# A change to a kernel

A Trainium2 kernel in raw Bass. Each change is traced through the code before it is run; then its result is given, and at the end why.

## The inputs

From the reference program:

~~~python
D_MODEL = 1024
BATCH = 1
SEQ = 256
DEPTH = 2
N_MIXERS = 2
D_FF = 2816
NORM_EPS = 1e-6
N_NORMS = 6
MACARON_WEIGHT = 0.5
GLA_HEADS = 4
GLA_DK = D_MODEL // 2
GLA_DV = D_MODEL
GLA_HK = GLA_DK // GLA_HEADS
GLA_HV = GLA_DV // GLA_HEADS
GLA_RANK = 16
GLA_GATE_NORMALIZER = 16.0
GLA_CHUNK = 64
GLA_IN = 2 * GLA_DK + 2 * GLA_DV + GLA_RANK
SSD_EXPAND = 2
SSD_DI = SSD_EXPAND * D_MODEL
SSD_HEADDIM = 64
SSD_HEADS = SSD_DI // SSD_HEADDIM
SSD_STATE = 128
SSD_GROUPS = 8
SSD_HPG = SSD_HEADS // SSD_GROUPS
SSD_CONV = 4
SSD_CHUNK = 64
SSD_CONV_DIM = SSD_DI + 2 * SSD_GROUPS * SSD_STATE
SSD_IN = SSD_DI + SSD_CONV_DIM + SSD_HEADS
kernel_name = 'hybrid_gla_ssd_macaron_sandwich'
_drawn_inputs = setup_inputs
def setup_inputs(seed: int = 0) -> dict:
    key = jax.random.key(seed)
    ks = jax.random.split(key, 20)
    f32 = jnp.float32
    n_gla = (DEPTH + 1) // 2
    n_ssd = DEPTH // 2
    def nrm(k, shape, scale):
        return jax.random.normal(k, shape, f32) * scale
    x = nrm(ks[0], (BATCH, SEQ, D_MODEL), 1.0)
    ffn_w_gate = nrm(ks[1], (DEPTH, 2, D_MODEL, D_FF), D_MODEL ** -0.5)
    ffn_w_up = nrm(ks[2], (DEPTH, 2, D_MODEL, D_FF), D_MODEL ** -0.5)
    ffn_w_down = nrm(ks[3], (DEPTH, 2, D_FF, D_MODEL), D_FF ** -0.5)
    norm_gain = 1.0 + nrm(ks[4], (DEPTH, N_NORMS, D_MODEL), 0.05)
    gla_w_in = nrm(ks[5], (n_gla, D_MODEL, GLA_IN), D_MODEL ** -0.5)
    gla_w_gk2 = nrm(ks[6], (n_gla, GLA_RANK, GLA_DK), GLA_RANK ** -0.5)
    gla_b_gk = nrm(ks[7], (n_gla, GLA_DK), 0.1)
    gla_norm = 1.0 + nrm(ks[8], (n_gla, GLA_DV), 0.05)
    gla_w_out = nrm(ks[9], (n_gla, GLA_DV, D_MODEL), GLA_DV ** -0.5)
    ssd_w_in = nrm(ks[10], (n_ssd, D_MODEL, SSD_IN), D_MODEL ** -0.5)
    ssd_conv_w = nrm(ks[11], (n_ssd, SSD_CONV, SSD_CONV_DIM), SSD_CONV ** -0.5)
    ssd_conv_b = nrm(ks[12], (n_ssd, SSD_CONV_DIM), 0.05)
    dt0 = jnp.exp(jax.random.uniform(ks[13], (n_ssd, SSD_HEADS), f32, math.log(1e-3), math.log(0.1)))
    ssd_dt_bias = dt0 + jnp.log(-jnp.expm1(-dt0))
    ssd_A_log = jnp.log(jax.random.uniform(ks[14], (n_ssd, SSD_HEADS), f32, 1.0, 16.0))
    ssd_D = 1.0 + nrm(ks[15], (n_ssd, SSD_HEADS), 0.1)
    ssd_norm = 1.0 + nrm(ks[16], (n_ssd, SSD_DI), 0.05)
    ssd_w_out = nrm(ks[17], (n_ssd, SSD_DI, D_MODEL), SSD_DI ** -0.5)
    return {'x': x, 'ffn_w_gate': ffn_w_gate, 'ffn_w_up': ffn_w_up, 'ffn_w_down': ffn_w_down,
            'norm_gain': norm_gain, 'gla_w_in': gla_w_in, 'gla_w_gk2': gla_w_gk2, 'gla_b_gk': gla_b_gk,
            'gla_norm': gla_norm, 'gla_w_out': gla_w_out, 'ssd_w_in': ssd_w_in, 'ssd_conv_w': ssd_conv_w,
            'ssd_conv_b': ssd_conv_b, 'ssd_dt_bias': ssd_dt_bias, 'ssd_A_log': ssd_A_log, 'ssd_D': ssd_D,
            'ssd_norm': ssd_norm, 'ssd_w_out': ssd_w_out}
def setup_inputs(seed=0):
    import zlib
    import numpy as np
    out = dict(_drawn_inputs(seed))
    spreads = {}
    factors = {}
    for name, (base, spread) in spreads.items():
        noise = np.random.default_rng([zlib.crc32(name.encode()), seed]).standard_normal(out[name].shape)
        drawn = base * np.exp(spread * noise) if base else spread * noise
        out[name] = __import__('jax').numpy.asarray(drawn.astype(out[name].dtype))
    for name, factor in factors.items():
        out[name] = (out[name] * factor).astype(out[name].dtype)
    return out
~~~

## The kernel

This version passes the check below. Parts that the changes do not touch are left out, as marked.

~~~python
from contextlib import ExitStack
import concourse.bass as bass
from concourse import mybir
ALU = mybir.AluOpType
ACT = mybir.ActivationFunctionType
F32 = mybir.dt.float32
F32R = mybir.dt.float32r
I32 = mybir.dt.int32
P = 128
T = 256
NT = T // P
D = 1024
# ... lines 13 to 16 left out
NF = D_FF // UW
EPS = 1e-6
CH = 64
HPG = 4
HD = 64
GLA_H = 4
GLA_RANK = 16
SSD_G = 8
SSD_H = 32
DI = 2048
CONV = 4
MAGIC = float(0x5F3759DF)
NEVER = -1.0e30
SLOT_P1, SLOT_P2, SLOT_P3, SLOT_O = 0, 1, 2, 3
# ... lines 31 to 37 stand in the diff
GROUP_COLS = HPG * T
PHASES = [("ffn", 0, 0), ("gla", 0, 0), ("ffn", 0, 1), ("ffn", 1, 0), ("ssd", 0, 0), ("ffn", 1, 1)]
NPH = len(PHASES)
# ... lines 41 to 46 left out
def out_unit(g, n, n0):
    if isinstance(g, int) and g == n - 1:
        return SLOT_P3, n + n0[SLOT_P3]
    return SLOT_O, g + n0[SLOT_O]
def used_before(phase, slot):
    return sum(uses_in(PHASES[q][0], slot) for q in range(phase))
# ... lines 53 to 62 left out
def gate_units_before(phase):
    return hidden_before(phase) + sum(PHASES[q][0] in PAIRED for q in range(phase))
# ... lines 65 to 70 left out
def pipeline(eng, n, body):
    body(0, True, False, False)
    body(1, True, True, False)
# ... lines 74 to 81 stand in the diff
    def __call__(self, ins):
        self.start(ins)
        self.wait()
    def start(self, ins):
        self.k += 1
        ins.then_inc(self.sem, 1)
    def wait(self):
        self.eng.wait_ge(self.sem, self.base + self.k)
    def body(self, i, start, per):
        self.before = self.base + self.k
        self.base, self.k = i * per + (self.before - start * per), 0
# ... lines 93 to 95 left out
def trunk(nc, x, ffn_w_gate, ffn_w_up, ffn_w_down, norm_gain, gla_w_in, gla_w_gk2, gla_b_gk,
          gla_norm, gla_w_out, ssd_w_in, ssd_conv_w, ssd_conv_b, ssd_dt_bias, ssd_A_log, ssd_D,
          ssd_norm, ssd_w_out, out):
    with ExitStack() as ctx:
        def sb(name, shape, dt=F32):
            return ctx.enter_context(nc.sbuf_tensor(name, shape, dt))
        def sem(name):
            return ctx.enter_context(nc.semaphore(name))
# ... lines 104 to 107 left out
        hT = sb("hT", [P, 2, 2, 2, T], F32R)
        exps = sb("exps", [P, SSD_G * GROUP_COLS])
# ... lines 110 to 114 left out
        fm = sb("fm", [P, 4, T])
        xdt = sb("xdt", [P, NT, 256])
        xw = sb("xw", [P, NT, 256])
        dx = sb("dx", [P, NT, 256])
        wm = sb("wm", [P, NT, HPG, P])
        zf = sb("zf", [P, NT, 256])
        zs = sb("zs", [P, NT, 256])
        vs = sb("vs", [P, NT, 256])
        yn = sb("yn", [P, NT, 256])
        dtw = sb("dtw", [P, KD, SSD_H])
        sw = sb("sw", [P, KD, 2, SSD_H], F32R)
        ident = sb("ident", [P, P])
        tri = sb("tri", [P, P])
        ones = sb("ones", [P, P])
        zr = sb("zr", [P, P], F32R)
        pcol = sb("pcol", [P, 2, P])
        xtok = scr[:, 0, 0:512].rearrange("p (t n) -> p t n", t=NT)
        st = scr[:, 0, 512:1280].rearrange("p (c n) -> p c n", c=3)
        bcb = scr[:, 0, 1280:1664]
# ... lines 134 to 139 left out
        cs_rows = nc.dram_tensor("cs_rows", (SSD_H, T), F32, kind="Internal").ap()
        hb = sb("hb", [P, 3, SSD_H])
        dtv = sb("dtv", [P, 8, NT, SSD_H])
        edl = sb("edl", [P, 4, SSD_H])
        sm = sb("sm", [P, 48])
        ps = ctx.enter_context(nc.psum_tensor("ps", [P, 8, 512], F32))
# ... lines 146 to 152 stand in the diff
            [sm[:, o + t:o + t + 1] for t in range(NT)] for o in (4, 6, 10, 12, 32, 34, 36, 38, 40, 42, 44))
        R, R2 = sm[:, 42:44], sm[:, 46:48]
        GAINED = scr[:, 1, D:2 * D], scr[:, 0, D:2 * D]
        DT, DA, CS, CSL, WST, CDEC, TA, TB = range(8)
        NEG = DA
        A, B, C, E = 4, 5, 6, 7
# ... lines 159 to 162 left out
        tile_mm = [sem(f"tile_mm{s}") for s in range(4)]
# ... lines 164 to 187 left out
        cs_copied, cs_stored, cs_causal, decay_done = (sem(n) for n in ("cs_copied", "cs_stored", "cs_causal", "decay_done"))
        cs_loaded = [sem(f"cs_loaded{g}") for g in range(SSD_G)]
        p1_out, p2_out, p3_out = sem("p1_out"), sem("p2_out"), sem("p3_out")
        conv_step, feat_done = sem("conv_step"), sem("feat_done")
        tok_T, tok_out, tok_mul = sem("tok_T"), sem("tok_out"), sem("tok_mul")
        e_mm, e_out, w_done = sem("e_mm"), sem("e_out"), sem("w_done")
        upd_mm, state_done = sem("upd_mm"), sem("state_done")
        in_mm, off_mm = sem("in_mm"), sem("off_mm")
# ... lines 196 to 201 stand in the diff
        @block.sync
        def _(sp):
# ... lines 204 to 376 left out
                def heads(ap, n):
                    return ap.rearrange("p t (h o) -> p t h o", o=1).broadcast_to([P, n, HPG, HD])
                def by_head(buf):
                    return buf[:, :, :].rearrange("p t (h d) -> p t h d", h=HPG)
# ... lines 381 to 413 left out
        def _(act):
            def hi(slot, count):
                act.wait_ge(loaded[slot], (count + 1) * 32)
                if not (isinstance(count, int) and count == 0):
                    act.wait_ge(tile_mm[slot], count * 2)
                act.activation(ws[:, slot, 0, :], raw[:, slot, :], ACT.Copy).then_inc(hi_done[slot], 1)
# ... lines 420 to 533 left out
                def body(u, down, par, early):
                    unit = u + units
                    hi(*down)
                    for q in range(3 if early else 2):
                        gate_up_hi(unit + 1, q)
                    for t in range(NT):
                        gate(unit, t, A)
                    hT_high(u + hiddens, 0, par)
                    hT_high(u + hiddens, 1, par)
                    for q in range(3 if early else 2, NQ):
                        gate_up_hi(unit + 1, q)
# ... lines 545 to 617 left out
            def ssd_start(n0):
# ... lines 619 to 636 left out
                for c in range(4):
                    act.wait_ge(conv_step, 12 if c > 1 else 6)
                    tile = c if c < 2 else 8 * c
                    act.activation(fm[:, c, :], ca[:, c, :], ACT.Silu, bias=pcol[:, 1, tile:tile + 1]).then_inc(feat_done, 1)
                tiles_out(SLOT_P3, n0[SLOT_P3], C, [zf[:, t, :] for t in range(2)], p3_out)
            def mixer(ph, kind, n):
                G = groups_before(kind)
# ... lines 644 to 653 stand in the diff
                                act.wait_ge(y_done, g - 1)
                            else:
                                act.wait_ge(y_out, 2 * (g - 1 + G))
                        act.wait_ge(p3_out if ssd else p2_out, 2 * (g - 1 + G) + 2)
                        act.activation(zs[:, :, :], zf[:, :, :], ACT.Silu).then_inc(zs_done, 1)
# ... lines 659 to 664 left out
                    def transposed(bank):
                        act.wait_ge(yT_mm, g - 2 + G + 1)
                        par = 0 if scan else 1
                        for j in range(2):
                            act.activation(hT[:, par, j, 0, :], ps[:, bank, j * T:(j + 1) * T], ACT.Copy,
                                           scale=pcol[:, 1, bass.ds(2 * g + (gain0 - 4 + j), 1)]).then_inc(yT_hi, 1)
# ... lines 671 to 681 left out
                    if proj:
                        hi(SLOT_P3, g + n0[SLOT_P3])
                        if ssd:
                            features_out(SLOT_P2, g + n0[SLOT_P2], g, 2, p2_out)
                        else:
                            tiles_out(SLOT_P2, g + n0[SLOT_P2], A, [zf[:, c, :] for c in range(2)], p2_out, RPRE)
# ... lines 688 to 699 stand in the diff
                        decays(g)
                    def feature(c):
                        act.wait_ge(conv_step, 12 * g + (12 if c > 1 else 6))
                        tile = 2 * g + c if c < 2 else g + 8 * c
                        act.activation(fm[:, c, :], ca[:, c, :], ACT.Silu,
                                       bias=pcol[:, 1, bass.ds(tile, 1)]).then_inc(feat_done, 1)
# ... lines 706 to 712 left out
                    if scan:
                        act.wait_ge(off_mm, g - 1 + G + 1)
                    if proj and ssd:
                        feature(3)
                    if scan:
                        if ssd:
                            act.wait_ge(y_done, g)
# ... lines 720 to 729 stand in the diff
            boundary(0)
            for ph, (kind, layer, which) in enumerate(PHASES):
                if kind == "ffn":
# ... lines 733 to 741 left out
        def _(dve):
            step = Links(dve, dve_step)
            def lo(slot, count):
                dve.wait_ge(hi_done[slot], count + 1)
                low_part(slot, slice(0, UNIT)).then_inc(lo_done[slot], 1)
# ... lines 747 to 762 left out
            def newton(y, mh, a, last):
                step(dve.scalar_tensor_tensor(out=a, in0=y, scalar=mh, in1=y, op0=ALU.mult, op1=ALU.mult))
                last(dve.scalar_tensor_tensor(out=y, in0=a, scalar=1.5, in1=y, op0=ALU.add, op1=ALU.mult))
# ... lines 766 to 808 left out
            def gate_up_lo(unit, q):
                dve.wait_ge(gu_hi, unit * 4 + (q + 1))
                c = slice(q * QW, (q + 1) * QW)
                dve.tensor_tensor(ws[:, 0:2, 1, c], raw[:, 0:2, c], ws[:, 0:2, 0, c].bitcast(F32),
                                  ALU.subtract).then_inc(gu_lo, 1)
# ... lines 814 to 822 left out
            def boundary(b):
# ... lines 824 to 841 left out
                if mixed:
# ... lines 843 to 852 left out
                    dve.tensor_tensor(sw[:, :, 1, 0:SSD_H], dtw[:, :, :], sw[:, :, 0, 0:SSD_H].bitcast(F32),
                                      ALU.subtract).then_inc(small_lo, 1)
                    x_low(b, 1, range(KD))
                    lo(SLOT_P2, used_before(b, SLOT_P2))
# ... lines 857 to 862 stand in the diff
                    x_low(b, 0, range(KD // 2, KD // 2 + 2))
                x_update(b, 1, 0)
                if b < NPH:
# ... lines 866 to 871 left out
            def ffn(ph):
# ... lines 873 to 972 left out
            def convolution(g, c0):
                for k in range(CONV - 1):
                    for j in range(2):
                        c = c0 + j
                        tile = 2 * g + c if c < 2 else g + 8 * c
                        src, tap = feat[:, c, k:k + T], pcol[:, 0, bass.ds(tile + 32 * k, 1)]
                        if k > 0:
                            dve.wait_ge(conv_step, 12 * g + (3 * c0 + 2 * k + j - 1))
                        dve.scalar_tensor_tensor(out=ca[:, c, :], in0=src, scalar=tap, in1=ca[:, c, :],
                                                 op0=ALU.mult, op1=ALU.add).then_inc(conv_step, 1)
# ... lines 983 to 1018 left out
            def mixer(ph, kind, n):
                G = groups_before(kind)
                n0 = first_use(ph)
                ssd = kind == "ssd"
                gain0 = GS0 if ssd else GG0
                def by_head(ap):
# ... lines 1025 to 1034 stand in the diff
                        for j in range(2):
                            dve.wait_ge(yT_hi, 2 * (g - 2 + G) + 2)
                            dve.scalar_tensor_tensor(out=hT[:, par, j, 1, :], in0=ps[:, bank, j * T:(j + 1) * T],
                                                     scalar=pcol[:, 1, bass.ds(2 * g + (gain0 - 4 + j), 1)],
                                                     in1=hT[:, par, j, 0, :].bitcast(F32), op0=ALU.mult,
                                                     op1=ALU.subtract).then_inc(yT_lo, 1)
                    if outp and (proj or not scan):
                        transposed(C)
                    if proj:
                        if ssd:
                            dve.wait_ge(p1_out, c0 + 2)
                            dve.wait_ge(feat_done, 4 * (g + G))
# ... lines 1047 to 1086 stand in the diff
                            dve.wait_ge(yT_mm, g - 1 + G)
                        if ssd:
                            dve.wait_ge(tok_mul, 4 * g)
                            dve.wait_ge(in_mm, g)
                            y_all = yn[:, :, :].rearrange("p t n -> p (t n)")
                            hs = bass.ds((g - 1) * HPG, HPG)
# ... lines 1093 to 1098 left out
                            dve.wait_ge(zs_done, g - 1 + G + 1)
                            dve.tensor_tensor(y_all, y_all, zs[:, :, :].rearrange("p t n -> p (t n)"), ALU.mult).then_inc(y_done, 1)
                        else:
                            dve.wait_ge(zs_done, g - 1 + G + 1)
                            for t in range(NT):
                                dve.wait_ge(y_sq, 2 * (g - 1 + G) + t + 1)
# ... lines 1105 to 1116 stand in the diff
                        ss = sm[:, 8:10]
                        if not ssd:
                            step(dve.tensor_tensor(sm[:, 24:26], ss, R2, ALU.mult))
# ... lines 1120 to 1123 left out
                        if ssd:
                            dve.wait_ge(y_done, g)
                        else:
# ... lines 1127 to 1133 stand in the diff
                per = SSD_STEPS if ssd else GLA_STEPS
                with dve.Fori(2, n - 1) as g:
                    step.body(g, 2, per)
# ... lines 1137 to 1144 stand in the diff
            for ph, (kind, layer, which) in enumerate(PHASES):
                if kind == "ffn":
                    ffn(ph)
# ... lines 1148 to 1156 left out
        def _(pe):
# ... lines 1158 to 1207 left out
            def token_tiles(slot, banks, tiles=(0, 1)):
                for t in tiles:
                    for k in range(KD):
                        for a, b in ((0, 0), (0, 1), (1, 0)):
                            mm = pe.matmul(ps[:, banks + t, 0:UW], xT[:, k, a, t * P:(t + 1) * P],
                                           ws[:, slot, b, k * UW:(k + 1) * UW],
                                           start=(k == 0 and a + b == 0), stop=(k == KD - 1 and a == 1),
                                           skip_group_check=True)
                    mm.then_inc(tile_mm[slot], 1)
# ... lines 1217 to 1221 left out
            def split(slot, count):
                pe.wait_ge(lo_done[slot], count + 1)
# ... lines 1224 to 1335 left out
            def ssd_start(ph, n0):
# ... lines 1337 to 1361 left out
                token_tiles(SLOT_P3, C)
            def mixer(ph, kind, n):
# ... lines 1364 to 1374 stand in the diff
                        if scan and not first:
                            pe.wait_ge(y_out, c0 - 2)
                        if scan:
                            pe.wait_ge(p2_out, c0)
                        feature_tiles(SLOT_P1, A)
                    def transpose_rows(bank):
                        pe.wait_ge(yn_done, 2 * (g - 2 + G) + 2)
                        for j in range(2):
                            for t in range(NT):
# ... lines 1384 to 1399 stand in the diff
                        transpose_rows(C)
# ... lines 1401 to 1414 stand in the diff
                        if ssd:
                            feature_tiles(SLOT_P2, A)
# ... lines 1417 to 1419 left out
                            open_banks()
                    if scan:
# ... lines 1422 to 1451 stand in the diff
                            pe.wait_ge(e_out, g)
                        if not ssd:
# ... lines 1454 to 1495 stand in the diff
                    pe.matmul(ps[:, 0, :].rearrange("p (o n) -> p o n", o=4), zr[:, :], zeros, start=True, stop=True,
                              skip_group_check=True)
            pe.wait_ge(consts, CONST_IDENT + 1)
            warm(5)
            pe.wait_ge(grow_in, 16)
            pe.transpose(ps[:, 3, 0:12 * KD], grow, ident[0:12 * KD, 0:12 * KD]).then_inc(gains_T, 1)
# ... lines 1502 to 1532 left out
~~~

## The check

Each version is built for the chip and then run in the instruction-level simulator with its race detector on. The run must end, and the outputs must be finite and agree with the reference within bounds. A version can fail by a data race, a semaphore race, a deadlock, NaN or inf, wrong values, a read of memory that it has not written, or a refusal by the build. The simulator fills memory that was never written with NaN and refuses most reads of bytes that still belong to an earlier tile.

## Change 1, to the kernel above

~~~diff
--- before.py
+++ after.py
@@ -31,7 +31,7 @@
 SLOT_DOWN = 2, 3
 NQ = 4
 QW = UNIT // NQ
-CONST_IDENT, CONST_EPS, CONST_ALL = 2, 5, 11
+CONST_IDENT, CONST_EPS, CONST_ALL = 2, 6, 12
 SSD_WEIGHTS = 4
 SSD_STEPS, GLA_STEPS = 15, 17
 MASKED_FIRST = 2
@@ -74,8 +74,6 @@
     with eng.Fori(2, n - 1) as g:
         body(g, True, True, True)
     body(n - 1, True, True, True)
-    body(n, False, True, True)
-    body(n + 1, False, False, True)
 class Links:
     def __init__(self, eng, sem):
         self.eng, self.sem, self.base, self.k = eng, sem, 0, 0
@@ -146,7 +144,7 @@
         grow = zf[0:12 * KD, 0, 0:P]
         JUNK = scr[:, 1, 0:D]
         NORMED = scr[:, 0, :].rearrange("p (t d) -> p t d", t=NT)
-        EPS_COL = {1.0: sm[:, 30:31], 0.5: sm[:, 31:32]}
+        EPS_COL = {1.0: sm[:, 30:31], 0.5: sm[:, 31:32], 1.0 / 16: sm[:, 28:29]}
         DUMMY = sm[:, 29:30]
         SS = [[sm[:, 2 * t + n:2 * t + n + 1] for n in range(2)] for t in range(NT)]
         SP, E0, ROOT, ROOTP, ME0, MH, RPOST, TMP, MHP, RPRE, TMPP = (
@@ -196,6 +194,8 @@
         y_done, y_sq, y_out, yn_done = sem("y_done"), sem("y_sq"), sem("y_out"), sem("yn_done")
         zs_done = sem("zs_done")
         yT_mm, yT_hi, yT_lo = sem("yT_mm"), sem("yT_hi"), sem("yT_lo")
+        in_first, y_tile, root_y = sem("in_first"), sem("y_tile"), sem("root_y")
+        tile0_T, tile0_hi, tile0_lo = sem("tile0_T"), sem("tile0_hi"), sem("tile0_lo")
         def gain_row(j):
             return norm_gain.rearrange("l n d -> (l n) d")[j:j + 1, :].broadcast_to([P, D])
         block = ctx.enter_context(nc.Block())
@@ -644,10 +644,63 @@
                 n0 = first_use(ph)
                 ssd = kind == "ssd"
                 gain0 = GS0 if ssd else GG0
+                def p3_tile(t, bank):
+                    act.wait_ge(tile_mm[SLOT_P3], (n - 1 + n0[SLOT_P3]) * 2 + t + 1)
+                    act.activation((zf if ssd else vs)[:, t, :], ps[:, bank, 0:T], ACT.Copy,
+                                   scale=1.0 if ssd else R2[:, t:t + 1]).then_inc(p3_out, 1)
+                def last_group():
+                    s, done = n - 1, 2 * (n - 1 + G)
+                    unit = gate_units_before(ph + 1)
+                    def gate_silu():
+                        act.wait_ge(p3_out if ssd else p2_out, done + 2)
+                        act.activation(zs[:, :, :], zf[:, :, :], ACT.Silu).then_inc(zs_done, 1)
+                    act.wait_ge(y_out, done)
+                    if not ssd:
+                        gate_silu()
+                    act.wait_ge(tok_T, s + G + 1)
+                    if ssd:
+                        act.wait_ge(tok_mul, 4 * s)
+                        act.activation(xtok[:, :, :].rearrange("p t n -> p (t n)"), ps[:, E, :], ACT.Copy).then_inc(tok_out, 1)
+                        act.wait_ge(e_mm, s + G + 1)
+                        act.activation(bcb[:, :], ps[:, B, 0:384], ACT.Copy).then_inc(e_out, 1)
+                    else:
+                        act.activation(xw[:, 0, 0:P], ps[:, E, 0:P], ACT.Copy).then_inc(tok_out, 1)
+                    for q in range(2):
+                        gate_up_hi(unit, q, ph + 1)
+                    p3_tile(1, A)
+                    if ssd:
+                        act.wait_ge(y_done, s)
+                        gate_silu()
+                    act.activation(DUMMY, EPS_COL[1.0], ACT.Sqrt)
+                    act.wait_ge(yT_mm, s + G)
+                    for j in range(2):
+                        act.activation(hT[:, 0, j, 0, :], ps[:, C, j * T:(j + 1) * T], ACT.Copy,
+                                       scale=pcol[:, 1, gain0 + 2 * (s - 1) + j:gain0 + 2 * (s - 1) + j + 1]).then_inc(yT_hi, 1)
+                    hi(*out_unit(s, n, n0))
+                    for q in range(2, NQ):
+                        gate_up_hi(unit, q, ph + 1)
+                    for t in range(NT):
+                        if ssd:
+                            act.wait_ge(y_tile, t + 1)
+                        elif t == 0:
+                            act.wait_ge(in_first, 1)
+                        else:
+                            act.wait_ge(off_mm, s + G + 1)
+                        act.activation(JUNK[:, t * 256:(t + 1) * 256], yn[:, t, :] if ssd else ps[:, A + t, 0:256],
+                                       ACT.Square, accum_out=sm[:, 8 + t:9 + t]).then_inc(y_sq, 1)
+                        act.wait_ge(y_sq, done + t + 1)
+                        act.activation(sm[:, 26 + t:27 + t], sm[:, 8 + t:9 + t], ACT.Sqrt, scale=1.0 if ssd else R2[:, t:t + 1],
+                                       bias=EPS_COL[1.0 / 16]).then_inc(root_y, 1)
+                    for t, made, bank, ready in ((0, (tile0_T, 2 if ssd else 1), C, tile0_hi), (1, (yT_mm, s + G + 1), E, yT_hi)):
+                        act.wait_ge(*made)
+                        for j in range(2):
+                            act.activation(hT[:, 1, j, 0, t * P:(t + 1) * P], ps[:, bank, j * P:(j + 1) * P], ACT.Copy,
+                                           scale=pcol[:, 1, gain0 + 2 * s + j:gain0 + 2 * s + j + 1]).then_inc(ready, 1)
                 def body(g, proj, scan, outp):
                     if not scan and not outp:
                         return
                     first = isinstance(g, int) and g == 1
+                    ahead = isinstance(g, int) and g == n - 1
                     if scan:
                         if not first:
                             if ssd:
@@ -688,12 +741,7 @@
                     if scan and ssd:
                         act.wait_ge(e_mm, g - 1 + G + 1)
                         act.activation(bcb[:, :], ps[:, C, 0:384], ACT.Copy).then_inc(e_out, 1)
-                    if scan and not proj:
-                        transposed(A)
-                    if isinstance(g, int) and g == n - 1:
-                        for q in range(NQ):
-                            gate_up_hi(gate_units_before(ph + 1), q, ph + 1)
-                    elif proj:
+                    if proj and not ahead:
                         hi(SLOT_P1, g + n0[SLOT_P1] + 1)
                         hi(SLOT_P2, g + n0[SLOT_P2] + 1)
                     if ssd and proj:
@@ -720,10 +768,13 @@
                         for t in range(NT):
                             act.activation(JUNK[:, t * 256:(t + 1) * 256], yn[:, t, :] if ssd else ps[:, A + t, 0:256],
                                            ACT.Square, accum_out=sm[:, 8 + t:9 + t]).then_inc(y_sq, 1)
-                    if proj:
+                    if ahead:
+                        p3_tile(0, C)
+                    elif proj:
                         tiles_out(SLOT_P3, g + n0[SLOT_P3], C, [(zf if ssd else vs)[:, t, :] for t in range(2)], p3_out,
                                   (1.0, 1.0) if ssd else [R2[:, t:t + 1] for t in range(2)])
                 pipeline(act, n, body)
+                last_group()
             act.dma_start(grow, norm_gain.rearrange("l n (k c) -> (l n k) c", c=P)).then_inc(grow_in, 16)
             act.dma_start(xres[:, 1, :], x[0, P:2 * P, :]).then_inc(x_in[1], 16)
             act.wait_ge(consts, CONST_EPS)
@@ -857,6 +908,8 @@
                     return
                 if b < NPH:
                     x_low(b, 0, range(KD // 2))
+                if b < NPH and PHASES[b - 1][0] != "ffn":
+                    gate_up_lo(gate_units_before(b), NQ - 1)
                 gained(b, 1, 1)
                 post_root(b, 1)
                 if b < NPH:
@@ -1025,10 +1078,96 @@
                     return ap.rearrange("p (h d) -> p h d", h=HPG)
                 def heads(ap, rows=P):
                     return ap.rearrange("p (h d) -> p h d", d=1).broadcast_to([rows, HPG, HD])
+                def decayed_scores(g, bank):
+                    if ssd:
+                        dve.wait_ge(e_out, g)
+                        cb = bcb[:, P:3 * P].rearrange("p (t i) -> p t i", t=2)
+                        dve.wait_ge(decay_done, g)
+                        decay = exps[:, bass.ds(g * GROUP_COLS - GROUP_COLS, GROUP_COLS)].rearrange("p (h t i) -> p h t i", h=HPG, t=NT)
+                        for t in range(NT):
+                            dve.tensor_tensor(wm[:, t, :, :], decay[:, :, t, :],
+                                              cb[:, t, :].rearrange("p (h i) -> p h i", h=1).broadcast_to([P, HPG, P]),
+                                              ALU.mult).then_inc(w_done, 1)
+                    else:
+                        dve.wait_ge(e_mm, g - 1 + G + 1)
+                        scores = ps[:, bank, 0:2 * P].rearrange("p (t i) -> p t i", t=2)
+                        past = tri[:, CH:P].rearrange("p (t i) -> p t i", t=1).broadcast_to([P, NT, CH])
+                        dve.tensor_tensor(wm[:, :, 0, CH:P], scores[:, :, CH:P], past, ALU.mult).then_inc(w_done, 1)
+                        past = tri[0:CH, 0:CH].rearrange("p (t i) -> p t i", t=1).broadcast_to([CH, NT, CH])
+                        dve.tensor_tensor(wm[0:CH, :, 0, 0:CH], scores[0:CH, :, 0:CH], past, ALU.mult).then_inc(w_done, 1)
+                def new_state(g):
+                    dve.wait_ge(upd_mm, G + g if ssd else g)
+                    dve.tensor_copy(st[:, 0, :], ps[:, E, 0:256]).then_inc(state_done, 1)
+                def last_group():
+                    s, done = n - 1, 2 * (n - 1 + G)
+                    out_slot = out_unit(s, n, n0)
+                    decayed_scores(n, B)
+                    for j in range(2):
+                        dve.wait_ge(yT_hi, done)
+                        dve.scalar_tensor_tensor(out=hT[:, 0, j, 1, :], in0=ps[:, C, j * T:(j + 1) * T],
+                                                 scalar=pcol[:, 1, gain0 + 2 * (s - 1) + j:gain0 + 2 * (s - 1) + j + 1],
+                                                 in1=hT[:, 0, j, 0, :].bitcast(F32), op0=ALU.mult,
+                                                 op1=ALU.subtract).then_inc(yT_lo, 1)
+                    new_state(n)
+                    dve.wait_ge(yT_mm, s + G)
+                    hs = slice(s * HPG, n * HPG)
+                    y, mh, a = sm[:, 18:20], sm[:, 22:24], sm[:, 20:22]
+                    def gated(t):
+                        if ssd and t == 0:
+                            dve.wait_ge(tok_mul, 4 * n)
+                            dve.wait_ge(in_first, 2)
+                            step(dve.tensor_tensor(yn[:, 0, :], ps[:, A, 0:256], dx[:, 0, :], ALU.add))
+                        elif ssd:
+                            dve.wait_ge(off_mm, s + G + 1)
+                            step.start(dve.tensor_tensor(yn[:, 1, :], ps[:, B, 0:256], dx[:, 1, :], ALU.add))
+                            step(dve.tensor_tensor(by_head(vs[:, 1, :]), by_head(ps[:, B, 256:512]), heads(dtv[:, CDEC, 1, hs]),
+                                                   ALU.mult))
+                            step(dve.tensor_tensor(yn[:, 1, :], yn[:, 1, :], vs[:, 1, :], ALU.add))
+                        dve.wait_ge(zs_done, s + G + 1)
+                        if ssd:
+                            dve.tensor_tensor(yn[:, t, :], yn[:, t, :], zs[:, t, :], ALU.mult).then_inc(y_tile, 1)
+                        else:
+                            dve.wait_ge(y_sq, done + t + 1)
+                            dve.tensor_tensor(yn[:, t, :], ps[:, A + t, 0:256], zs[:, t, :], ALU.mult).then_inc(y_out, 1)
+                    def normed(t):
+                        c = slice(t, t + 1)
+                        dve.wait_ge(y_sq, done + t + 1)
+                        if ssd:
+                            step.start(dve.tensor_scalar(mh[:, c], sm[:, 8 + t:9 + t], -0.5, -128.0 * EPS, ALU.mult, ALU.add))
+                        else:
+                            step(dve.tensor_tensor(mh[:, c], sm[:, 8 + t:9 + t], R2[:, c], ALU.mult))
+                            step.start(dve.tensor_scalar(mh[:, c], mh[:, c], -0.5, -128.0 * EPS, ALU.mult, ALU.add))
+                        dve.wait_ge(root_y, (2 if ssd else 0) + t + 1)
+                        step(dve.reciprocal(y[:, c], sm[:, 26 + t:27 + t]))
+                        newton(y[:, c], mh[:, c], a[:, c], step)
+                        if ssd:
+                            dve.wait_ge(y_tile, t + 1)
+                        else:
+                            step(dve.tensor_tensor(y[:, c], y[:, c], R[:, c], ALU.mult))
+                            dve.wait_ge(y_out, done + t + 1)
+                        dve.tensor_scalar(yn[:, t, :], yn[:, t, :], y[:, c], 16.0, ALU.mult, ALU.mult).then_inc(yn_done, 1)
+                    def transposed(t):
+                        made, bank, ready = ((tile0_hi, 4 if ssd else 2), C, tile0_lo) if t == 0 else ((yT_hi, done + 2), E, yT_lo)
+                        dve.wait_ge(*made)
+                        for j in range(2):
+                            dve.scalar_tensor_tensor(out=hT[:, 1, j, 1, t * P:(t + 1) * P], in0=ps[:, bank, j * P:(j + 1) * P],
+                                                     scalar=pcol[:, 1, gain0 + 2 * s + j:gain0 + 2 * s + j + 1],
+                                                     in1=hT[:, 1, j, 0, t * P:(t + 1) * P].bitcast(F32), op0=ALU.mult,
+                                                     op1=ALU.subtract).then_inc(ready, 1)
+                    gated(0)
+                    gated(1)
+                    normed(0)
+                    normed(1)
+                    lo(*out_slot)
+                    transposed(0)
+                    transposed(1)
+                    for q in range(NQ - 1):
+                        gate_up_lo(gate_units_before(ph + 1), q)
                 def body(g, proj, scan, outp):
                     if not scan and not outp:
                         return
                     first = isinstance(g, int) and g == 1
+                    ahead = isinstance(g, int) and g == n - 1
                     c0 = g * 2 + 2 * G
                     def transposed(bank):
                         par = 0 if scan else 1
@@ -1047,40 +1186,21 @@
                             convolution(g, 0)
                         lo(SLOT_P3, g + n0[SLOT_P3])
                     if scan:
-                        if ssd:
-                            dve.wait_ge(e_out, g)
-                            cb = bcb[:, P:3 * P].rearrange("p (t i) -> p t i", t=2)
-                            dve.wait_ge(decay_done, g)
-                            decay = exps[:, bass.ds(g * GROUP_COLS - GROUP_COLS, GROUP_COLS)].rearrange("p (h t i) -> p h t i", h=HPG, t=NT)
-                            for t in range(NT):
-                                dve.tensor_tensor(wm[:, t, :, :], decay[:, :, t, :],
-                                                  cb[:, t, :].rearrange("p (h i) -> p h i", h=1).broadcast_to([P, HPG, P]),
-                                                  ALU.mult).then_inc(w_done, 1)
-                            dve.wait_ge(upd_mm, G + g)
-                            dve.tensor_copy(st[:, 0, :], ps[:, E, 0:256]).then_inc(state_done, 1)
-                        else:
-                            dve.wait_ge(e_mm, g - 1 + G + 1)
-                            scores = ps[:, C, 0:2 * P].rearrange("p (t i) -> p t i", t=2)
-                            past = tri[:, CH:P].rearrange("p (t i) -> p t i", t=1).broadcast_to([P, NT, CH])
-                            dve.tensor_tensor(wm[:, :, 0, CH:P], scores[:, :, CH:P], past, ALU.mult).then_inc(w_done, 1)
-                            past = tri[0:CH, 0:CH].rearrange("p (t i) -> p t i", t=1).broadcast_to([CH, NT, CH])
-                            dve.tensor_tensor(wm[0:CH, :, 0, 0:CH], scores[0:CH, :, 0:CH], past, ALU.mult).then_inc(w_done, 1)
-                    if scan and not proj:
-                        transposed(A)
-                    if isinstance(g, int) and g == n - 1:
-                        for q in range(2):
-                            gate_up_lo(gate_units_before(ph + 1), q)
-                    elif proj:
-                        lo(SLOT_P1, g + n0[SLOT_P1] + 1)
-                    if scan:
-                        if not ssd:
-                            dve.wait_ge(upd_mm, g)
-                            dve.tensor_copy(st[:, 0, :], ps[:, E, 0:256]).then_inc(state_done, 1)
-                    if proj:
-                        if ssd:
+                        decayed_scores(g, C)
+                        if ssd and ahead:
                             dve.wait_ge(p2_out, c0 + 2)
                             convolution(g, 2)
-                        else:
+                        if ssd:
+                            new_state(g)
+                    if proj and not ahead:
+                        lo(SLOT_P1, g + n0[SLOT_P1] + 1)
+                    if scan and not ssd:
+                        new_state(g)
+                    if proj:
+                        if ssd and not ahead:
+                            dve.wait_ge(p2_out, c0 + 2)
+                            convolution(g, 2)
+                        elif not ssd:
                             decayed(g, c0, (1, 3, 0))
                     if scan:
                         if not first:
@@ -1105,12 +1225,9 @@
                                 dve.tensor_tensor(yn[:, t, :], ps[:, A + t, 0:256], zs[:, t, :], ALU.mult).then_inc(y_out, 1)
                             if proj:
                                 decayed(g, c0, (2,))
-                    if isinstance(g, int) and g == n - 1:
-                        for q in range(2, NQ):
-                            gate_up_lo(gate_units_before(ph + 1), q)
-                    elif proj:
+                    if proj and not ahead:
                         lo(SLOT_P2, g + n0[SLOT_P2] + 1)
-                    elif scan:
+                    if ssd and ahead:
                         lo(*out_unit(g - 1, n, n0))
                     if scan:
                         dve.wait_ge(y_sq, 2 * (g - 1 + G) + 2)
@@ -1127,7 +1244,7 @@
                             dve.wait_ge(y_out, 2 * (g - 1 + G) + 2)
                         for t in range(NT):
                             dve.tensor_scalar(yn[:, t, :], yn[:, t, :], y[:, t:t + 1], None, ALU.mult).then_inc(yn_done, 1)
-                    if scan and proj:
+                    if scan and not ahead:
                         lo(*out_unit(g - 1, n, n0))
                 body(0, True, False, False)
                 body(1, True, True, False)
@@ -1137,8 +1254,7 @@
                     body(g, True, True, True)
                 step.after(n - 3, per)
                 body(n - 1, True, True, True)
-                body(n, False, True, True)
-                body(n + 1, False, False, True)
+                last_group()
             dve.wait_ge(consts, CONST_EPS)
             boundary(0)
             dve.wait_ge(consts, CONST_ALL)
@@ -1364,11 +1480,96 @@
                 G = groups_before(kind)
                 n0 = first_use(ph)
                 ssd = kind == "ssd"
+                def rows():
+                    if ssd:
+                        for t in range(NT):
+                            for j in range(2):
+                                o = (2 * t + j) * P
+                                mm = pe.transpose(ps[:, E, o:o + P], fm[:, j, t * P:(t + 1) * P], ident[:, :])
+                    else:
+                        mm = pe.transpose(ps[:, E, 0:P], fm[:, 3, 0:P], ident[:, :])
+                    mm.then_inc(tok_T, 1)
+                def scores(bank):
+                    if ssd:
+                        pe.transpose(ps[:, bank, 0:P], fm[:, 2, 0:P], ident[:, :])
+                        for t in range(NT):
+                            i = slice(t * P, (t + 1) * P)
+                            mm = pe.matmul(ps[:, bank, P + t * P:2 * P + t * P], fm[:, 2, i], fm[:, 3, i], start=True,
+                                           stop=True, skip_group_check=True)
+                    else:
+                        for c in range(4):
+                            i, r = slice(c * CH, (c + 1) * CH), slice((c % 2) * CH, (c % 2 + 1) * CH)
+                            mm = pe.matmul(ps[r, bank, c * CH:(c + 1) * CH], fm[:, 1, i], fm[:, 0, i], start=True, stop=True,
+                                           skip_group_check=True)
+                        for o, keys, queries in ((CH, 3, 1), (3 * CH, 2, 0)):
+                            mm = pe.matmul(ps[0:CH, bank, o:o + CH], fm[:, 3, keys * CH:(keys + 1) * CH],
+                                           fm[:, 2, queries * CH:(queries + 1) * CH], start=True, stop=True,
+                                           skip_group_check=True)
+                    mm.then_inc(e_mm, 1)
+                def update():
+                    keys, vals = (bcb[:, 0:P], xw[:, 0, :]) if ssd else (xw[:, 0, 0:P], vs[:, 0, :])
+                    pe.matmul(ps[:, E, 0:256], keys, vals, start=True, stop=True, skip_group_check=True).then_inc(upd_mm, 1)
+                def inside(t, bank, col):
+                    if not ssd:
+                        return pe.matmul(ps[:, A + t, 0:256], wm[:, t, 0, :], vs[:, t, :], start=True, stop=(t == 0),
+                                         skip_group_check=True)
+                    for h in range(HPG):
+                        o = col + h * HD
+                        mm = pe.matmul(ps[:, bank, o:o + HD], wm[:, t, h, :], xdt[:, t, h * HD:(h + 1) * HD],
+                                       start=True, stop=True, skip_group_check=True)
+                    return mm
+                def from_state(col):
+                    pe.matmul(ps[:, B, col:col + 256], fm[:, 3 if ssd else 2, P:2 * P], st[:, 0, :], start=ssd, stop=True,
+                              skip_group_check=True).then_inc(off_mm, 1)
+                def last_group():
+                    s, done = n - 1, 2 * (n - 1 + G)
+                    slot, count = out_unit(s, n, n0)
+                    before = out_unit(s - 1, n, n0)
+                    def tile_T(t, bank, ready):
+                        pe.wait_ge(yn_done, done + t + 1)
+                        for j in range(2):
+                            mm = pe.transpose(ps[:, bank, j * P:(j + 1) * P], yn[:, t, j * P:(j + 1) * P], ident[:, :])
+                        mm.then_inc(ready, 1)
+                    pe.wait_ge(p3_out, done + 1)
+                    pe.wait_ge(yn_done, done)
+                    for j in range(2):
+                        for t in range(NT):
+                            mm = pe.transpose(ps[:, C, j * T + t * P:j * T + (t + 1) * P], yn[:, t, j * P:(j + 1) * P], ident[:, :])
+                    mm.then_inc(yT_mm, 1)
+                    pe.wait_ge(tok_out, s + G + 1)
+                    if ssd:
+                        pe.wait_ge(e_out, n)
+                        pe.wait_ge(tok_mul, 4 * s + 1)
+                    update()
+                    if ssd:
+                        pe.wait_ge(tok_mul, 4 * s + 2)
+                    pe.wait_ge(w_done, done + 2)
+                    pe.wait_ge(p3_out, done + 2)
+                    inside(0, A, 0).then_inc(in_first, 1)
+                    inside(1, B, 0)
+                    pe.wait_ge(state_done, G + n if ssd else n)
+                    from_state(256 if ssd else 0)
+                    split(*before)
+                    pe.wait_ge(yT_lo, done)
+                    down_half(before[0], 0, 0, 0)
+                    down_half(before[0], 0, 0, 1)
+                    down_half(before[0], 0, 1, 0)
+                    tile_T(0, C, tile0_T)
+                    down_half(before[0], 0, 1, 1)
+                    split(slot, count)
+                    pe.wait_ge(tile0_lo, 4 if ssd else 2)
+                    down_half(slot, 1, 0, 0, last=True)
+                    tile_T(1, E, yT_mm)
+                    down_half(slot, 1, 0, 1, last=True)
+                    pe.wait_ge(yT_lo, done + 2)
+                    down_half(slot, 1, 1, 0, last=True)
+                    x_transposed(ph + 1, 0)
+                    down_half(slot, 1, 1, 1, last=True)
                 def body(g, proj, scan, outp):
                     if not scan and not outp:
                         return
                     first = isinstance(g, int) and g == 1
-                    last = not proj and not scan
+                    ahead = isinstance(g, int) and g == n - 1
                     c0 = g * 2 + 2 * G
                     if proj:
                         split(SLOT_P1, g + n0[SLOT_P1])
@@ -1384,16 +1585,13 @@
                                 mm = pe.transpose(ps[:, bank, j * T + t * P:j * T + (t + 1) * P],
                                                   yn[:, t, j * P:(j + 1) * P], ident[:, :])
                         mm.then_inc(yT_mm, 1)
-                    def add_output(o, tiles=(0, 1), last=False):
+                    def add_output(o):
                         slot, count = out_unit(o, n, n0)
                         split(slot, count)
                         pe.wait_ge(yT_lo, 2 * (o + G) + 2)
-                        par = 1 if isinstance(o, int) and o == n - 1 else 0
-                        for t in tiles:
-                            down_half(slot, par, t, 0, last=last)
-                            if last and t == 1:
-                                x_transposed(ph + 1, 0)
-                            down_half(slot, par, t, 1, last=last)
+                        for t in range(NT):
+                            for half in range(2):
+                                down_half(slot, 0, t, half)
                     if outp and (proj or not scan):
                         if scan:
                             pe.wait_ge(p3_out, c0)
@@ -1401,14 +1599,7 @@
                     if scan:
                         pe.wait_ge(feat_done, 4 * (g - 1 + G) + (2 if ssd else 4))
                         pe.wait_ge(p3_out, 2 * (g - 1 + G) + 2)
-                        for t in range(NT):
-                            if ssd:
-                                for j in range(2):
-                                    o = (2 * t + j) * P
-                                    mm = pe.transpose(ps[:, E, o:o + P], fm[:, j, t * P:(t + 1) * P], ident[:, :])
-                        if not ssd:
-                            mm = pe.transpose(ps[:, E, 0:P], fm[:, 3, 0:P], ident[:, :])
-                        mm.then_inc(tok_T, 1)
+                        rows()
                     if proj:
                         split(SLOT_P2, g + n0[SLOT_P2])
                         pe.wait_ge(p1_out, c0 + 2)
@@ -1422,30 +1613,9 @@
                         if outp and proj:
                             pe.wait_ge(yT_lo, 2 * (g - 2 + G) + 2)
                         pe.wait_ge(feat_done, 4 * (g - 1 + G) + 4)
-                        if ssd:
-                            pe.transpose(ps[:, C, 0:P], fm[:, 2, 0:P], ident[:, :])
-                            for t in range(NT):
-                                i = slice(t * P, (t + 1) * P)
-                                mm = pe.matmul(ps[:, C, P + t * P:2 * P + t * P], fm[:, 2, i], fm[:, 3, i], start=True,
-                                               stop=True, skip_group_check=True)
-                        else:
-                            for c in range(4):
-                                i, r = slice(c * CH, (c + 1) * CH), slice((c % 2) * CH, (c % 2 + 1) * CH)
-                                mm = pe.matmul(ps[r, C, c * CH:(c + 1) * CH], fm[:, 1, i], fm[:, 0, i], start=True, stop=True,
-                                               skip_group_check=True)
-                            for o, keys, queries in ((CH, 3, 1), (3 * CH, 2, 0)):
-                                mm = pe.matmul(ps[0:CH, C, o:o + CH], fm[:, 3, keys * CH:(keys + 1) * CH],
-                                               fm[:, 2, queries * CH:(queries + 1) * CH], start=True, stop=True,
-                                               skip_group_check=True)
-                        mm.then_inc(e_mm, 1)
+                        scores(C)
                     if outp and proj:
                         add_output(g - 2)
-                    elif last:
-                        add_output(n - 1, (0,), True)
-                        add_output(n - 2, (1,))
-                        add_output(n - 1, (1,), True)
-                    if scan and not proj:
-                        transpose_rows(A)
                     if scan:
                         pe.wait_ge(tok_out, g - 1 + G + 1)
                         if ssd:
@@ -1454,42 +1624,32 @@
                             pe.wait_ge(w_done, 2 * (g - 1 + G) + 2)
                         if ssd:
                             pe.wait_ge(tok_mul, 4 * (g - 1) + 2)
-                        if proj:
-                            pe.wait_ge(p2_out, c0 + 2)
+                        pe.wait_ge(p2_out, c0 + 2)
+                        update()
+                        pe.wait_ge(w_done, 2 * (g - 1 + G) + 2)
+                        inside(0, A, 0)
+                        mm = inside(1, A, 256)
                         if ssd:
-                            pe.matmul(ps[:, E, 0:256], bcb[:, 0:P], xw[:, 0, :], start=True, stop=True,
-                                      skip_group_check=True).then_inc(upd_mm, 1)
-                            pe.wait_ge(w_done, 2 * (g - 1 + G) + 2)
-                        else:
-                            pe.matmul(ps[:, E, 0:256], xw[:, 0, 0:P], vs[:, 0, :], start=True, stop=True,
-                                      skip_group_check=True).then_inc(upd_mm, 1)
-                        if not proj:
-                            pe.wait_ge(yT_lo, 2 * (g - 2 + G) + 2)
-                        if ssd:
-                            for t in range(NT):
-                                for h in range(HPG):
-                                    o = t * 256 + h * HD
-                                    mm = pe.matmul(ps[:, A, o:o + HD], wm[:, t, h, :], xdt[:, t, h * HD:(h + 1) * HD],
-                                                   start=True, stop=True, skip_group_check=True)
                             mm.then_inc(in_mm, 1)
-                            pe.wait_ge(state_done, G + g)
-                            pe.matmul(ps[:, B, 0:256], fm[:, 3, P:2 * P], st[:, 0, :], start=True, stop=True,
-                                      skip_group_check=True).then_inc(off_mm, 1)
-                        else:
-                            for t in range(NT):
-                                pe.matmul(ps[:, A + t, 0:256], wm[:, t, 0, :], vs[:, t, :], start=True, stop=(t == 0),
-                                          skip_group_check=True)
-                            pe.wait_ge(state_done, g)
-                            pe.matmul(ps[:, B, 0:256], fm[:, 2, P:2 * P], st[:, 0, :], start=False, stop=True,
-                                      skip_group_check=True).then_inc(off_mm, 1)
-                    if scan and not proj:
-                        add_output(n - 2, (0,))
-                    if proj:
+                        pe.wait_ge(state_done, G + g if ssd else g)
+                        from_state(0)
+                    if ahead:
+                        split(SLOT_P3, g + n0[SLOT_P3])
+                        pe.wait_ge(state_done, G + g if ssd else g)
+                        token_tiles(SLOT_P3, C, (0,))
+                        pe.wait_ge(feat_done, 4 * (g + G) + 2)
+                        rows()
+                        pe.wait_ge(y_out, 2 * (g - 1 + G) + 2)
+                        pe.wait_ge(feat_done, 4 * (g + G) + 4)
+                        scores(B)
+                        token_tiles(SLOT_P3, A - 1, (1,))
+                    elif proj:
                         split(SLOT_P3, g + n0[SLOT_P3])
                         if scan:
                             pe.wait_ge(state_done, G + g if ssd else g)
                         token_tiles(SLOT_P3, C)
                 pipeline(pe, n, body)
+                last_group()
             def warm(count):
                 zeros = zr[:, :].rearrange("p (o n) -> p o n", o=1).broadcast_to([P, 4, P])
                 for _ in range(count):
~~~

### Trace

1. The diff, in order.
   - Constants: `CONST_EPS` 5→6, `CONST_ALL` 11→12; `EPS_COL` gains key 1/16 at `sm[:, 28:29]`.
   - `pipeline` drops trips n and n+1.
   - Six semaphores are added: `in_first`, `y_tile`, `root_y`, `tile0_T`, `tile0_hi`, `tile0_lo`.
   - ACT: `p3_tile` and `last_group` are added. `body` loses its `scan and not proj` part and the next phase's `gate_up_hi`, and splits the P3 read at `ahead`.
   - DVE: `boundary` takes `gate_up_lo(..., NQ - 1)`. `decayed_scores`, `new_state` and `last_group` are added. In `body` the order of convolution, state and `lo` calls changes for trip n-1.
   - PE: helpers and `last_group` are added. Trip n-1 sends P3 tile 0 to bank C and tile 1 to bank A, group n-1's rows to E and its scores to B.

2. Constants. Columns 26, 27 and 28 of `sm` miss the groups 4, 6, 10, 12, 32..44, 46, and also 8:10, 18:26 and 29..31. The Newton constant is `-0.5*ss - 128*EPS`, so the root must be sqrt(ss + 256·EPS). Key 1/16 gives that if the unprinted fill is EPS/key², as the keys 1.0 and 0.5 suggest. The fill itself is left out. One more constant agrees with both counts rising by one.

3. New semaphores over both mixers (GLA n=4, then SSD n=8).
   - `in_first`: GLA reaches 1, SSD waits for 2. One increment per phase, as needed.
   - `root_y`: 1, 2, then 3, 4, against `(2 if ssd else 0) + t + 1`.
   - `tile0_T`: 1 then 2. `tile0_hi` and `tile0_lo`: two per phase, waited at 2 then 4.
   - `y_tile` is used in SSD only, 1 and 2.
   - `yT_mm` gets s+G from the rows of group s-1 and s+G+1 from `tile_T(1, E, yT_mm)`. Counts agree.

4. PE, trip n-1, GLA: does `rows()` read `fm[:, 3]` too early under `feat_done` 4(g+G)+2? The DVE call is `decayed(g, c0, (1, 3, 0))`, whose first two entries are 1 and 3. Its body is left out, so the order of its increments rests on that tuple; it supports the lower count.

5. PE banks in trip n-1. Tile 0 goes to C after the scores there were read (`w_done`, or `e_out` for SSD). `rows()` writes E after `state_done`. `scores(B)` and tile 1 in bank A follow `pe.wait_ge(y_out, 2 * (g - 1 + G) + 2)`, which the GLA increments attach to the reads of `ps[:, A + t]`, each after its `y_sq`. The rows of group s-1 go to C only after `p3_out` done+1, the read of tile 0. `inside` takes A and B after `p3_out` done+2 and `w_done` done+2. For GLA no bank conflict appears here.

6. DVE weight splits: which `lo(*out_unit(...))` calls remain? The old code had one per scanned group: the bottom `if scan and proj: lo(*out_unit(g-1, n, n0))` for g = 1..n-1 and `elif scan: lo(*out_unit(g - 1, n, n0))` for g = n. That covers units 0..n-1.
   The new code has:
   - bottom: `if scan and not ahead:`, so g = 1..n-2, units 0..n-3;
   - `if ssd and ahead:`, so g = n-1 in SSD only, unit n-2;
   - `last_group`: `lo(*out_slot)` with `out_slot = out_unit(s, n, n0)`, unit n-1.
   For SSD, n=8: units 0..5, 6, 7. All are present. For GLA, n=4: units 0, 1, then 3. Unit 2 has no call.

7. Could unit 2 of GLA be split elsewhere? Old lines 1120 to 1123 are left out, but they sit in the root computation and are unchanged. A call there would have split each unit twice in the passing version. `last_group` on DVE prints whole: `decayed_scores`, the transposed low parts, `new_state`, `gated`, `normed`, `lo(*out_slot)`, `transposed`, `gate_up_lo`. None touches unit 2.

8. Does another unit raise the same semaphore? `out_unit(2, 4, n0)` gives `SLOT_O, 2 + n0[SLOT_O]`, slot 3. `out_unit(3, 4, n0)` gives `SLOT_P3`, slot 2, so `lo(*out_slot)` raises `lo_done[2]`. With n0 uses before the phase, `lo_done[3]` stands at n0 + 2 after units 0 and 1.

9. The waiting side. PE `last_group` has `before = out_unit(s - 1, n, n0)`, which is (3, 2 + n0), then `split(*before)`, whose first line is `pe.wait_ge(lo_done[slot], count + 1)`: `lo_done[3]` ≥ n0 + 3. The value is n0 + 2. Every earlier wait of PE can be met; this one cannot be met by anything DVE does in this phase.

10. Can DVE get out of the phase and raise slot 3 in the next ffn? After `lo(*out_slot)` it runs `transposed(0)`, which waits for `tile0_hi` ≥ 2. ACT raises that only after `tile0_T` ≥ 1. PE raises `tile0_T` in `tile_T(0, C, tile0_T)`, which stands after `split(*before)` and three `down_half` calls. So PE waits for DVE, DVE for ACT, ACT for PE. The circle is closed for phase 1, the GLA mixer.

11. Remaining places, briefly. `step.start` followed by `step(...)` waits for both increments, so `mh` and `y` are complete before Newton. In SSD, `xtok` is rewritten after `tok_mul` 4·s. `gate_up_lo` for q=3 now runs in `boundary(b)` after a mixer, with q 0..2 before it, so the count order 1..4 is kept. New PSUM operands are VectorE and ScalarE reads of fp32 PSUM and TensorE writes to PSUM; each VectorE instruction has at most one PSUM tensor input, the limit the Trainium skill gives in PSUM — Partial Sum Buffer.

12. Weighing. The missing split of GLA output unit n-2 depends on no timing: PE stops at `split(*before)` with `lo_done[3]` one short, while DVE and ACT stop behind it. The printed part of the GLA path shows no race or refused operand ahead of that point. The forecast is a deadlock in the first mixer phase.

Verdict before the run: it deadlocks (chance of passing: 3 in 100).

### Result

The version deadlocked.

~~~text
DeadlockException: Deadlock detected!
simulate(): machine quiescent with 22 timeline(s) still parked — deadlock:
  core 0 I-1234: parked on SemWait { wait: SyncWait { sync_type: semaphore, id: 209, ant_name: Some("tile0_T"), wait_mode: sem_ge_imm, wait_value: Some(1), wait_reg: None }, receive_overhead_ns: 8 }
  core 0 I-220: parked on SemWait { wait: SyncWait { sync_type: semaphore, id: 111, ant_name: Some("lo_done3"), wait_mode: sem_ge_imm, wait_value: Some(8), wait_reg: None }, receive_overhead_ns: 0 }
  core 0 I-3107: parked on SemWait { wait: SyncWait { sync_type: semaphore, id: 210, ant_name: Some("tile0_hi"), wait_mode: sem_ge_imm, wait_value: Some(2), wait_reg: None }, receive_overhead_ns: 7 }
[cut]
~~~

## Trying a fix

Steps 6 to 10 found this. I-220 waits for `lo_done3` at 8, the count that PE's `split(*before)` waits for too; I-1234 and I-3107 wait for `tile0_T` 1 and `tile0_hi` 2, the circle behind it. The message is cut. GLA needs its old split of unit n-2 back.

~~~diff
--- before.py
+++ after.py
@@ -1245,5 +1245,5 @@
                         for t in range(NT):
                             dve.tensor_scalar(yn[:, t, :], yn[:, t, :], y[:, t:t + 1], None, ALU.mult).then_inc(yn_done, 1)
-                    if scan and not ahead:
+                    if scan and not (ssd and ahead):
                         lo(*out_unit(g - 1, n, n0))
                 body(0, True, False, False)
~~~

GLA trip n-1 again splits unit n-2 at the place of the passing version, before `last_group`, so `lo_done[3]` reaches the count of `split(*before)`. SSD keeps its earlier call, and each unit is split once. `lo` adds no step to the `Links` count. The remaining risk is a fault hidden behind the first one, in the SSD tail or in the left-out `down_half`, boundary and constant lines; the printed counts and bank waits agree, which outweighs it. Chance of passing: 80 in 100.

The patched version passed the check.

The pass confirms that one `lo` call for GLA unit n-2 was all that the check found missing; the patched version was not run on a chip. The patch cures the fault, adds no wait beyond the old split and keeps the rest of the change. It gives up only an earlier place for that split, such as the one SSD has under `if ssd and ahead:`; dropping `ssd and` there might serve too, untested.

## Why change 1 failed

The rule comes from the code: `split` waits for count + 1, so DVE owes one `lo` per output unit and slot, in each kind of phase. Before the change the bottom `if scan and proj:` was also reached at trip n-1, for both kinds, and supplied unit n-2. A chip should hang too, since no engine can still reach a call that raises the semaphore; not run.

The trace in hindsight. The forecast was right, and for the right cause. Step 6 decided it by listing the `lo` calls by trip and by kind; steps 8 to 10 followed the shortfall to the circle, and they hold. The runs bear out step 7, which argued that no left-out line splits unit 2. Step 2 rested on an unprinted fill of the constant, step 4 on the left-out body of `decayed`. The patched version shows that neither fails the check. "Every earlier wait of PE can be met" in step 9 was asserted without a count; the pass of the patched version bears it out.

To carry over. When the last trips of a pipelined loop shared by two kinds of phase are rewritten, list for each kind which trip raises each per-unit semaphore, and compare the total with the count that each consumer waits for.
